# A change to a kernel

A Trainium2 kernel in Tile. Each change is traced through the code before it is run; then its result is given, and at the end why.

## The inputs

From the reference program:

~~~python
D_MODEL = 1024
BATCH = 1
SEQ = 1024
DEPTH = 1
N_Q_HEADS = 8
N_KV_HEADS = 2
HEAD_DIM = 64
WINDOW = 128
ATTN_BLOCK = WINDOW
ROPE_THETA = 10000.0
MLSTM_HEADS = 4
MLSTM_HEAD_DIM = 128
MLSTM_CHUNK = 64
CONV_WIDTH = 4
D_FF = -(-8 * D_MODEL // (3 * 256)) * 256
NORM_EPS = 1e-6
ATTN_Q_WIDTH = N_Q_HEADS * HEAD_DIM
ATTN_KV_WIDTH = N_KV_HEADS * HEAD_DIM
MLSTM_WIDTH = MLSTM_HEADS * MLSTM_HEAD_DIM
IN_SPLIT_SIZES = (ATTN_Q_WIDTH, ATTN_KV_WIDTH, ATTN_KV_WIDTH,
                  MLSTM_WIDTH, MLSTM_WIDTH, MLSTM_WIDTH, MLSTM_WIDTH,
                  MLSTM_HEADS, MLSTM_HEADS, D_MODEL, D_MODEL)
IN_WIDTH = sum(IN_SPLIT_SIZES)
RET_HEADS = 8
DSA_HEADS = 8
RET_WIDTH = RET_HEADS * HEAD_DIM
DSA_WIDTH = DSA_HEADS * HEAD_DIM
MIX_WIDTH = RET_WIDTH + DSA_WIDTH
IDX_HEADS = 8
IDX_DIM = 64
TOPK_MAX = 256
RET_CHUNK = 128
Q_BLOCK = 128
D_FF_2 = 2816
CONV_WIDTH_2 = 3
EPS = 1e-6
_drawn_inputs = setup_inputs
def setup_inputs(seed=0):
    out = dict(first_inputs(seed))
    for name, value in second_inputs(seed + 1).items():
        if name != "x":
            out[name + "_2"] = value
    return out
def setup_inputs(seed=0):
    import zlib
    import numpy as np
    out = dict(_drawn_inputs(seed))
    spreads = {}
    factors = {'conv_b': 8.0,
     'attn_sinks': 7.722,
     'mix_norm_post_2': 4.027,
     'ffn_norm_pre_2': 3.753,
     'ffn_norm_post_2': 5.511,
     'conv_b_2': 7.57}
    for name, (base, spread) in spreads.items():
        noise = np.random.default_rng([zlib.crc32(name.encode()), seed]).standard_normal(out[name].shape)
        drawn = base * np.exp(spread * noise) if base else spread * noise
        out[name] = __import__('jax').numpy.asarray(drawn.astype(out[name].dtype))
    for name, factor in factors.items():
        out[name] = (out[name] * factor).astype(out[name].dtype)
    return out
~~~

## The kernel

This version passes the check below. Parts that the changes do not touch are left out, as marked.

~~~python
import itertools
import math
from contextlib import ExitStack
import numpy as np
import concourse.bass as bass
from concourse import mybir
F32 = mybir.dt.float32
F32R = mybir.dt.float32r
BF16 = mybir.dt.bfloat16
I32 = mybir.dt.int32
AF = mybir.ActivationFunctionType
ALU = mybir.AluOpType
AX = mybir.AxisListType
P = 128
S = 1024
D = 1024
NT = S // P
KT = D // P
NF = 22
EPS = 1e-6
HALF = 512
# ... lines 22 to 50 left out
    def at(self, lag, fn, early=False):
# ... lines 52 to 55 left out
class Builder:
    def __init__(self, tc, I, out, dbg=None):
        self.tc, self.nc, self.I, self.out, self.dbg = tc, tc.nc, I, out, dbg or {}
    def pool(self, es, name, bufs=1, space=None):
        kw = dict(name=name, bufs=bufs, reuse_waits="tile")
        if space is not None:
            kw["space"] = space
        return es.enter_context(self.tc.tile_pool(**kw))
    def setup(self, es):
        nc = self.nc
        self.big = self.pool(es, "big", 3)
        self.wp = self.pool(es, "wp")
        self.cp = self.pool(es, "cp")
        self.rows = self.pool(es, "rows", 3)
        self.psp = es.enter_context(self.tc.tile_pool(name="psp", bufs=8, space=bass.MemoryType.PSUM))
        self.dram = es.enter_context(self.tc.tile_pool(name="dram", bufs=1, space=bass.MemoryType.DRAM))
        self.ident = self.cp.tile([P, P], F32, name="ident")
        nc.sync.dma_start(self.ident, self.I["ident"])
        self.cols = self.cp.tile([P, NCOLS], F32, name="cols")
        nc.sync.dma_start(self.cols, self.I["cols"])
        self.ones = self.cp.tile([P, P], F32, name="ones")
        nc.vector.memset(self.ones, 1.0)
        self.ccol = self.cp.tile([P, KT], F32, name="ccol")
        nc.sync.dma_start(self.ccol, self.I["c"])
        self.mhalf = self.cp.tile([P, 8], F32, name="mhalf")
        nc.vector.memset(self.mhalf, -0.5)
        self.zeros = self.cp.tile([P, 8], F32, name="zeros")
        nc.vector.memset(self.zeros, 0.0)
    def ps(self):
        return self.psp.tile([P, 512], F32, tag="pa", bufs=3, name="pa")
    def pd(self):
        return self.psp.tile([P, 512], F32, tag="pd", bufs=4, name="pd")
    def bigtile(self, shape, dt):
        return self.big.tile(shape, dt, tag="big", name="big")
    def mm3(self, ps, lh, ll, rh, rl, start, stop):
        mm = self.nc.tensor.matmul
        mm(ps, lh, rh, start=start, stop=False)
        mm(ps, lh, rl, start=False, stop=False)
        mm(ps, ll, rh, start=False, stop=stop)
    def row(self, src):
        t = self.rows.tile([P, D], F32, tag="row", name="row")
        self.nc.sync.dma_start(t, src.partition_broadcast(P))
        return t
    def rstd(self, pool, ssum, n, width, eps=EPS):
        nc = self.nc
        v = pool.tile([P, width], F32, tag="rs_v", bufs=8, name="rs_v")
        nc.vector.tensor_scalar(v, ssum, 1.0 / n, eps, op0=ALU.mult, op1=ALU.add)
        r = pool.tile([P, width], F32, tag="rs_r", bufs=8, name="rs_r")
        nc.gpsimd.tensor_tensor(out=r, in0=v, in1=self.mhalf[:, :width], op=ALU.pow)
        return r
    def transpose_split(self, x, tbl, big, kt0, nkt):
        nc = self.nc
        for g in range(0, nkt, 4):
            ps = self.ps()
            for k in range(4):
                nc.tensor.transpose(ps[:, k * P : (k + 1) * P], x[:, (g + k) * P : (g + k + 1) * P], self.ident)
            src = ps.rearrange("p (k t) -> p k t", k=4)
            hi, lo = (big[:, i, kt0 + g : kt0 + g + 4, tbl * P : (tbl + 1) * P] for i in range(2))
            nc.scalar.activation(hi, src, AF.Copy)
            nc.vector.tensor_sub(lo, src, hi.bitcast(F32))
    def dense(self, pool, bigs, held, w0, names, x_src, x_mid, x_dst, rows, rows2, conv, ahead=None):
        nc = self.nc
        steps = Steps()
        W = {("o", i): w for i, w in enumerate(w0)}
        src = lambda kind, i: self.I["wu"][UNITS[names.get(kind, kind)] + i]
        grow, arow, shift = rows
        mid, nxt = [], []
        def fetch(kind, i, lags, **kw):
            W[kind, i] = self.weights_later(steps, src(kind, i), lags, **kw)
        def after(lag, fn):
            steps.at(math.ceil(lag), fn, early=lag != int(lag))
        def run(slots):
            for slot in slots:
                steps.run(early=True)
                slot()
                steps.run()
                steps.now += 1
        def load(tb, x):
            xin = pool.tile([P, D], F32, tag="xin", bufs=2, name="xin")
            nc.sync.dma_start(xin, x[tb * P : (tb + 1) * P, :])
            return xin
        def square(x, ss):
            junk = pool.tile([P, D], BF16, tag="junk", bufs=1, name="junk")
            nc.scalar.activation(junk[:, : x.shape[1]], x, AF.Square, accum_out=ss)
        def column(tag, width=1):
            return pool.tile([P, width], F32, tag=tag, bufs=8, name=tag)
        def residual(tb, y, r, xin, dst, row, shift, lags):
            ss = column("ss")
            def add():
                x = xin()
                nc.vector.scalar_tensor_tensor(x, y, r, x, op0=ALU.mult, op1=ALU.add)
                nc.sync.dma_start(dst[tb * P : (tb + 1) * P, :], x)
                if row is not None:
                    square(x, ss)
                    after(lags[1], lambda: scale(x, self.rstd(pool, ss, D, 1)))
            def scale(x, r2):
                def apply():
                    nc.vector.scalar_tensor_tensor(y, x, r2, row, op0=ALU.mult, op1=ALU.mult)
                    if shift is not None:
                        nc.gpsimd.tensor_tensor(out=y, in0=y, in1=shift, op=ALU.add)
                after(lags[2], apply)
            after(lags[0], add)
        def turn(x, tb, dst):
            if tb % 4 == 0:
                dst.append(self.bigtile([P, 2, KT, HALF], F32R))
            self.transpose_split(x[:, tb, :], tb % 4, dst[-1], 0, KT)
        mix = self.bigtile([P, NT, D], F32)
        sss = pool.tile([P, NT, 4], F32, name="mss")
        def part(u, tb, ps):
            c = slice(u * 256, (u + 1) * 256)
            nc.vector.tensor_mul(mix[:, tb, c], ps[:, :256], grow[:, c])
            square(ps[:, :256], sss[:, tb, u : u + 1])
        def proj(u, tb):
            def slot():
                part(u, tb, self.tok_major(bigs, tb, *W["o", u], 256))
                if u == 3:
                    xin = load(tb, x_src)
                    ss = column("ss")
                    nc.vector.reduce_sum(ss, sss[:, tb, :], axis=AX.X)
                    residual(tb, mix[:, tb, :], self.rstd(pool, ss, D, 1), lambda: xin, x_mid, arow, shift, (1, 1, 0.5))
                    if tb == 3:
                        for i in range(4):
                            after(2 * i + 0.5, lambda t=i: turn(mix, t, mid))
                    if tb == 7:
                        for i in range(4):
                            after((i if shift is None else 2 * i) + 0.5, lambda t=4 + i: turn(mix, t, mid))
            return slot
        def hid_tile(shape):
            return pool.tile(shape, F32R, tag="hid", bufs=3 if conv else 4, name="hid")
        for tb, ps in held.items():
            part(0, tb, ps)
        first = [tb for tb in (5, 6, 7, 0, 1, 2, 3, 4) if tb not in held] if held else list(range(NT))
        slots = [(0, tb) for tb in first] + [(1, tb) for tb in range(NT)]
        slots += [(2, 0), (2, 1), (3, 0), (3, 1)] + [(u, tb) for tb in range(2, NT) for u in (2, 3)]
        calls = {(1, 0): lambda: fetch("o", 2, (1, 2, 3, 4)), (1, 5): lambda: fetch("o", 3, (3, 3, 4, 4)),
                 (3, 1): lambda: fetch("gu", 0, (4, 5, 6, 7), dst=hid_tile), (2, 6): lambda: fetch("gu", 1, (4, 5, 6, 7))}
        if ("o", 1) not in W:
            calls[0, 0] = lambda: fetch("o", 1, range(4, 8))
        run([(lambda s=s: (calls.get(s, int)(), proj(*s)())) for s in slots])
        hidden, acc = {}, []
        rows2 = rows2()
        def gate_up(f):
            w = W["gu", f]
            prev, pss, cs = [None, None], {}, {}
            def convolve(h, j, ps):
                col = j * NF + f
                wc = [self.cols[:, C_CONV2W + i * 2 * NF + col : C_CONV2W + i * 2 * NF + col + 1] for i in range(3)]
                bc = self.cols[:, C_CONV2B + col : C_CONV2B + col + 1]
                raw = pool.tile([P, 2 + HALF], F32, tag=f"raw{j}", bufs=2, name="craw")
                if h == 0:
                    nc.gpsimd.memset(raw[:, 0:2], 0.0)
                else:
                    nc.gpsimd.tensor_copy(raw[:, 0:2], prev[j][:, HALF : HALF + 2])
                prev[j] = raw
                nc.scalar.activation(raw[:, 2:], ps, AF.Copy)
                cv = cs[j] = pool.tile([P, HALF], F32, tag=f"cv{j}", bufs=2, name="cv")
                nc.scalar.activation(cv, ps, AF.Identity, scale=wc[2], bias=bc)
                nc.vector.scalar_tensor_tensor(cv, raw[:, 1 : 1 + HALF], wc[1], cv, op0=ALU.mult, op1=ALU.add)
                nc.vector.scalar_tensor_tensor(cv, raw[:, 0:HALF], wc[0], cv, op0=ALU.mult, op1=ALU.add)
            def product(h):
# ... lines 216 to 218 left out
                g, u = (cs[0], cs[1]) if conv else (pss[0], pss[1])
# ... lines 220 to 223 left out
                nc.gpsimd.tensor_tensor(out=lo, in0=sg, in1=hi.bitcast(F32), op=ALU.subtract)
            def slot(h, j, half):
# ... lines 226 to 230 left out
                if half:
                    if conv:
# ... lines 233 to 236 left out
        def down(gs, tb, c):
            if not acc:
                acc.append(self.bigtile([P, NT, D], F32))
# ... lines 240 to 242 left out
            for n, f in enumerate(fs):
                w = W["dn", f // 2]
                cw = slice(f % 2 * D + c * 512, f % 2 * D + (c + 1) * 512)
# ... lines 246 to 249 left out
            else:
                nc.vector.tensor_add(a, a, ps)
        def both(gs, tb):
            for c in range(2):
                down(gs, tb, c)
        def finish(tb, xin, row):
            a = acc[0][:, tb, :]
            ss = column("ss")
            square(a, ss)
            def scale():
                r = self.rstd(pool, ss, D, 1)
                nc.gpsimd.tensor_tensor(out=a, in0=a, in1=rows2[0], op=ALU.mult)
                residual(tb, a, r, xin, x_dst, row, None, (1, 1, 1))
            after(1, scale)
        def units(seq, nxt_unit):
            for i, (kind, n) in enumerate(seq):
                slots = gate_up(n) if kind == "gu" else [lambda tb=tb: both((n,), tb) for tb in range(NT)]
                if (kind, n) != ("gu", 0):
                    fetch(*(seq + [nxt_unit])[i + 1], range(4, 8))
                run(slots)
        seq, ready = [], 0
        G = NF // 2
        for g in range(G - 1 if ahead is None else G - 2):
            n = min(NF, 2 * g + 3)
            seq += [("gu", f) for f in range(ready, n)] + [("dn", g)]
            ready = n
        seq += [("gu", f) for f in range(ready, NF)]
        if not conv:
            a, b = gate_up(0), gate_up(1)
            run(a[:4] + b[:4] + a[4:])
            fetch("gu", 2, range(4))
            run(b[4:])
            seq = seq[2:]
        units(seq, ("dn", G - 1 if ahead is None else G - 2))
        if ahead is None:
            g = G - 1
            xs = self.bigtile([P, NT, D], F32)
            for tb in range(NT):
                nc.sync.dma_start(xs[:, tb, :], x_mid[tb * P : (tb + 1) * P, :])
            halves = [slice(c * 512, (c + 1) * 512) for c in range(2)]
            ready = []
            def store(tb, y, r, parts):
                x = xs[:, tb, :]
                for h in parts:
                    nc.vector.scalar_tensor_tensor(x[:, h], y[:, h], r, x[:, h], op0=ALU.mult, op1=ALU.add)
                    nc.sync.dma_start(x_dst[tb * P : (tb + 1) * P, h], x[:, h])
            def slot(tb):
                ss, st = column("ss2", 2), column("ss")
                y = pool.tile([P, D], F32, tag="xin", bufs=2, name="yout")
                for c, h in enumerate(halves):
                    down((g,), tb, c)
                    a = acc[0][:, tb, h]
                    square(a, ss[:, c : c + 1])
                    nc.gpsimd.tensor_tensor(out=y[:, h], in0=a, in1=rows2[0][:, h], op=ALU.mult)
                if ready:
                    store(*ready.pop(), [slice(0, D)])
                nc.vector.tensor_add(st, ss[:, 0:1], ss[:, 1:2])
                ready.append((tb, y, self.rstd(pool, st, D, 1)))
            run([lambda tb=tb: slot(tb) for tb in range(NT)])
            store(*ready.pop(), halves)
            return None, None
        g = (G - 2, G - 1)
        (unit, then), fn = ahead
        def end(tb):
            xin = []
            steps.at(1, lambda: xin.append(load(tb, x_mid)), early=True)
            finish(tb, lambda: xin[0], rows2[1])
            after(5.5, lambda: turn(acc[0], tb, nxt))
        def merged(tb, c):
            down(g, tb, c)
            if c:
                end(tb)
# ... lines 322 to 337 stand in the diff
    def column_sums(self, acc):
        pss = [self.pd() for _ in range(2)]
        for k in range(KT):
            self.nc.tensor.matmul(pss[k // 4][:, k % 4 * P : (k % 4 + 1) * P], acc[:, k * P : (k + 1) * P], self.ones, start=True, stop=True)
        return pss
    def ada_rest(self, j):
        nc = self.nc
        tile = lambda: self.rows.tile([P, D], F32, tag="row", name="row")
        g = (R_GPOSTM, None, R_GPREF, R_GPOSTF)[j]
        c0 = D * (2 + j)
        acc = tile()
        nc.gpsimd.memset(acc, 0.0)
        nc.sync.dma_start(acc[0:1, :], self.I["b_ada"][:, c0 : c0 + D])
        raws = []
        for k in range(KT + 1):
            if k < KT:
                raws.append(tile())
                nc.sync.dma_start(raws[k], self.I["w_ada"][k * P : (k + 1) * P, c0 : c0 + D])
            if k:
                nc.vector.scalar_tensor_tensor(acc, raws[k - 1], self.ccol[:, k - 1 : k], acc, op0=ALU.mult, op1=ALU.add)
                yield
        if g is not None:
            gv = tile()
            nc.sync.dma_start(gv[0:1, :], self.I["rowvecs"][g : g + 1, :])
        for c in range(2):
            cs = slice(c * 512, (c + 1) * 512)
            ps = self.pd()
            nc.tensor.matmul(ps, self.ones, acc[:, cs], start=True, stop=True)
            if g is None:
                nc.vector.tensor_copy(acc[0:1, cs], ps[0:1, :])
            else:
                nc.vector.scalar_tensor_tensor(acc[0:1, cs], ps[0:1, :], 1.0 if j == 2 else 0.0, gv[0:1, cs], op0=ALU.add, op1=ALU.mult)
            yield
        nc.sync.dma_start(self.modrow[j : j + 1, :], acc[0:1, :])
    def first_norm(self, pool, gp):
        nc, I = self.nc, self.I
        xt = self.bigtile([P, KT, S], F32)
        stg = [self.bigtile([P, 4, 2048], F32) for _ in range(2)]
        acc = pool.tile([P, 2048], F32, name="ada_acc")
        ss = pool.tile([P, NT], F32, name="n1_ss")
        eps = pool.tile([P, 1], F32, name="n1_eps")
        nc.gpsimd.memset(eps, EPS)
        nc.gpsimd.memset(acc, 0.0)
        xs = []
        ada = lambda k: nc.sync.dma_start(stg[k // 4][:, k % 4, :], I["w_ada"][k * P : (k + 1) * P, 0:2048])
        for tb in range(NT):
            xin = pool.tile([P, D], F32, tag="xin", bufs=6, name="xin")
            nc.sync.dma_start(xin, I["x"][tb * P : (tb + 1) * P, :])
            xs.append(xin)
            if tb == 5:
                self.load_rope(gp)
                nc.sync.dma_start(acc[0:1, :], I["b_ada"][:, 0:2048])
            if tb >= 5:
                ada(tb - 5)
        for k in range(3, KT):
            ada(k)
        def stat(tb):
            junk = pool.tile([P, D], BF16, tag="junk", bufs=1, name="junk")
            m = ss[:, tb : tb + 1]
            nc.scalar.activation(junk, xs[tb], AF.Square, scale=D ** -0.5, accum_out=m)
            nc.gpsimd.tensor_tensor(out=m, in0=m, in1=eps, op=ALU.add)
            nc.gpsimd.tensor_tensor(out=m, in0=m, in1=self.mhalf[:, 0:1], op=ALU.pow)
        def scale(tb):
            nc.scalar.activation(xs[tb], xs[tb], AF.Copy, scale=ss[:, tb : tb + 1])
        def turn(tb):
            for g in range(2):
                ps = self.ps()
                for k in range(4):
                    kt = g * 4 + k
                    nc.tensor.transpose(ps[:, k * P : (k + 1) * P], xs[tb][:, kt * P : (kt + 1) * P], self.ident)
                nc.scalar.activation(xt[:, g * 4 : g * 4 + 4, tb * P : (tb + 1) * P], ps.rearrange("p (k t) -> p k t", k=4), AF.Copy)
        pipeline(NT, [stat, scale, turn])
        rope_rest = self.rope_tables(pool)
        halves = [slice(0, D), slice(D, 2 * D)]
        for k in range(KT):
            for c in halves if k == KT - 1 else (slice(0, 2 * D),):
                nc.vector.scalar_tensor_tensor(acc[:, c], stg[k // 4][:, k % 4, c], self.ccol[:, k : k + 1], acc[:, c], op0=ALU.mult, op1=ALU.add)
        ab = gp.tile([P, 2, KT], F32, name="n1_ab")
        for i in range(2):
            pss = self.column_sums(acc[:, halves[i]])
            for q, ps in enumerate(pss):
                c = slice(q * 4, q * 4 + 4)
                src = ps.rearrange("p (k t) -> p k t", k=4)[:, :, 0]
                if i == 0:
                    nc.vector.tensor_copy(ab[:, 1, c], src)
                else:
                    nc.vector.scalar_tensor_tensor(ab[:, 0, c], src, 1.0, self.cols[:, C_GPREM + q * 4 : C_GPREM + q * 4 + 4], op0=ALU.add, op1=ALU.mult)
        rope_rest()
        return xt, ab
    def modulate(self, xt, ab, big, h, k):
        nc = self.nc
        src = xt[:, k, h * HALF : (h + 1) * HALF]
        a, b = ab[:, 0, k : k + 1], ab[:, 1, k : k + 1]
        nc.vector.tensor_scalar(src, src, a, b, op0=ALU.mult, op1=ALU.add)
        hi = big[:, 0, k, :]
        nc.scalar.activation(hi, src, AF.Copy)
        return lambda: nc.vector.tensor_tensor(out=big[:, 1, k, :], in0=src, in1=hi.bitcast(F32), op=ALU.subtract)
    def tok_major(self, bigs, tb, wh, wl, n):
        big, tok = bigs[tb // 4], slice(tb % 4 * P, (tb % 4 + 1) * P)
        ps = self.pd()
        for k in range(KT):
            w = slice(k * n, (k + 1) * n)
            self.mm3(ps[:, :n], big[:, 0, k, tok], big[:, 1, k, tok], wh[:, w], wl[:, w], k == 0, k == KT - 1)
        return ps
    def weights_later(self, steps, src, lags, n=2048, lo_engine=None, dst=None):
        nc = self.nc
        raw = self.wp.tile([P, n], F32, tag="raw", bufs=1, name="raw")
        nc.sync.dma_start(raw, src)
        w = []
        m = n // len(lags)
        def piece(i):
            if i == 0:
                for tag in ("whi", "wlo"):
# ... lines 451 to 457 stand in the diff
    def t1k(self, name):
        return self.mx.tile([P, 256], F32, tag="t1k", bufs=self.rings[0], name=name)
    def t2k(self, name, dt=F32):
        return self.mx.tile([P, 512], dt, tag="t2k", bufs=self.rings[1], name=name)
    def rotate(self, src, heads, tb):
        nc = self.nc
        n = heads * 64
        cos, sin = self.cos[:, tb, :], self.sin[:, tb, :]
        a, b = self.t1k("ra")[:, :n], self.t1k("rb")[:, :n]
        sv, av, bv = (x.rearrange("p (h d) -> p h d", d=64) for x in (src, a, b))
        nc.vector.tensor_tensor(out=av, in0=sv, in1=cos[:, None, :].to_broadcast([P, heads, 64]), op=ALU.mult)
        for o, i in ((0, 32), (32, 0)):
            nc.vector.tensor_tensor(
                out=bv[:, :, o : o + 32], in0=sv[:, :, i : i + 32],
                in1=sin[:, None, o : o + 32].to_broadcast([P, heads, 32]), op=ALU.mult)
        nc.gpsimd.tensor_tensor(out=a, in0=a, in1=b, op=ALU.add)
        return a
    def split_keys(self, k, st):
        nc = self.nc
        v = st.rearrange("p (h v e d) -> p h v e d", h=2, v=2, e=2)
        kv = k.rearrange("p (h d) -> p h d", h=2)[:, :, None, :].to_broadcast([P, 2, 2, 64])
        nc.scalar.activation(v[:, :, 0], kv, AF.Copy)
        nc.gpsimd.tensor_tensor(out=v[:, :, 1], in0=kv, in1=v[:, :, 0].bitcast(F32), op=ALU.subtract)
    def stack_keys(self, st, dsts, tb, ps):
        nc = self.nc
        for i in range(4):
            nc.tensor.transpose(ps[:, i * P : (i + 1) * P], st[:, i * P : (i + 1) * P].bitcast(F32), self.ident)
        for h, dst in enumerate(dsts):
            nc.scalar.activation(
                dst[:, :, tb * P : (tb + 1) * P], ps[:, h * 256 : (h + 1) * 256].rearrange("p (v t) -> p v t", t=P), AF.Copy)
    def split_heads(self, src):
        nc = self.nc
        st = self.t2k("qs", F32R)
        v = st.rearrange("p (h v d) -> p h v d", h=4, v=2)
        sv = src.rearrange("p (h d) -> p h d", d=64)
        nc.scalar.activation(v[:, :, 0, :], sv, AF.Copy)
        nc.gpsimd.tensor_tensor(out=v[:, :, 1, :], in0=sv, in1=v[:, :, 0, :].bitcast(F32), op=ALU.subtract)
        return st
    def stack_heads(self, st, dst, dve=False):
        nc = self.nc
        ps = self.ps()
        for h in range(4):
            nc.tensor.transpose(ps[:, h * P : (h + 1) * P], st[:, h * P : (h + 1) * P].bitcast(F32), self.ident)
        if dve:
            nc.vector.tensor_copy(dst, ps)
        else:
            nc.scalar.activation(dst, ps, AF.Copy)
    def load_rope(self, pool):
        self.posi = pool.tile([P, NT], I32, name="posi")
        self.nc.sync.dma_start(self.posi, self.I["pos"])
        self.inv = pool.tile([P, 32], F32, name="inv")
        self.nc.sync.dma_start(self.inv, self.I["inv_freq"].partition_broadcast(P))
    def rope_tables(self, tmp):
        nc = self.nc
        pos = tmp.tile([P, NT], F32, name="posf")
        nc.vector.tensor_copy(pos, self.posi)
        inv = self.inv
        r = tmp.tile([P, NT, 32], F32, name="rang")
        k = tmp.tile([P, NT, 32], F32, name="rk")
        nc.vector.tensor_tensor(
            out=r, in0=pos[:, :, None].to_broadcast([P, NT, 32]), in1=inv[:, None, :].to_broadcast([P, NT, 32]), op=ALU.mult)
        for scale in (4096.0, 1.0):
            nc.vector.tensor_scalar(k, r, 1.0 / (2 * math.pi * scale), MAGIC, op0=ALU.mult, op1=ALU.add)
            nc.vector.tensor_scalar(k, k, MAGIC, None, op0=ALU.subtract)
            for piece in TWO_PI:
                nc.vector.scalar_tensor_tensor(r, k, -piece * scale, r, op0=ALU.mult, op1=ALU.add)
        cs = self.rows.tile([P, 2, NT, 64], F32, tag="row", name="cs1")
        cos, sin = cs[:, 0], cs[:, 1]
        lim = 3.1415925
        c = tmp.tile([P, NT, 32], F32, name="rc")
        nc.vector.tensor_scalar(c, r, math.pi / 2, None, op0=ALU.add)
        nc.vector.tensor_scalar(k, c, math.pi, -2 * math.pi, op0=ALU.is_gt, op1=ALU.mult)
# ... lines 530 to 549 left out
    def swa_unit(self, steps, g, kt, va):
        nc = self.nc
        sink, nsink = self.sinks[:, g * 4 : (g + 1) * 4], self.nsinks[:, g * 4 : (g + 1) * 4]
        def project(tb, ps):
# ... lines 554 to 562 left out
            def scores():
                keys = slice((tb + 1 - nk) * P, (tb + 1) * P)
                nm = self.mx.tile([P, 4], F32, tag="sw_nm", bufs=3, name="sw_nm")
                den = it["den"] = self.mx.tile([P, 4], F32, tag="sw_den", bufs=4, name="sw_den")
# ... lines 567 to 581 left out
                es = self.mx.tile([P, 4], F32, tag="sw_es", bufs=3, name="sw_es")
# ... lines 583 to 622 left out
    def mlstm_gates(self, gates, pool):
# ... lines 624 to 627 left out
        for kind, dst in enumerate((ig, f)):
# ... lines 629 to 644 left out
        nc.vector.scalar_tensor_tensor(f, f, 0.0, e, op0=ALU.min, op1=ALU.subtract)
# ... lines 646 to 691 left out
    def mlstm_units(self, pool, p):
# ... lines 693 to 697 left out
        def conv(w, j, h, ps):
            ft = w * 4 + 2 * p + j
            wc = [self.cols[:, C_CONVW + i * 8 + ft : C_CONVW + i * 8 + ft + 1] for i in range(4)]
            raw = self.mx.tile([P, 3 + HALF], F32, tag="craw", bufs=2, name="craw")
            if h == 0:
                nc.gpsimd.memset(raw[:, 0:3], 0.0)
            else:
                nc.gpsimd.tensor_copy(raw[:, 0:3], prev[w, j][:, HALF : HALF + 3])
            prev[w, j] = raw
            nc.scalar.activation(raw[:, 3:], ps, AF.Copy)
            cv = self.t2k("cv")
            nc.scalar.activation(cv, ps, AF.Identity, scale=wc[3], bias=self.cols[:, C_CONVB + ft : C_CONVB + ft + 1])
            for i in (2, 1, 0):
                nc.vector.scalar_tensor_tensor(cv, raw[:, i : i + HALF], wc[i], cv, op0=ALU.mult, op1=ALU.add)
# ... lines 712 to 722 left out
        return st, conv, values, ogate
    def mlstm_pair(self, steps, pool, p, st):
# ... lines 725 to 797 left out
        def finish(h, c):
# ... lines 799 to 803 left out
            for j in range(2):
                nc.vector.tensor_scalar(y[:, j * P : (j + 1) * P], num[:, c, j, 0:128], mv[:, c, j, 0:1], fac[:, c, j : j + 1],
                                        op0=ALU.subtract, op1=ALU.mult)
# ... lines 807 to 830 left out
    def merge_load(self, dst, src, k):
        nc = self.nc
        raw = self.rows.tile([P, S], F32, tag="row", name="yraw")
        nc.sync.dma_start(raw, src[:, k, :])
        nc.scalar.activation(dst[:, 0, k, :], raw, AF.Copy)
        nc.vector.tensor_sub(dst[:, 1, k, :], raw, dst[:, 0, k, :].bitcast(F32))
    def merge_unit(self, steps, out, u):
        nc = self.nc
        ts = {}
        def fetch(j, h):
            f, tok = 2 * u + j, slice(h * HALF, (h + 1) * HALF)
            ts[j, h] = []
            for b in range(2):
                tg = self.mx.tile([P, HALF], F32, tag=f"mtg{b}", bufs=3 - b, name="mtg")
                nc.sync.dma_start(tg, (self.tga, self.tgm)[b][:, f, tok])
                ts[j, h].append(tg)
        def part(j, h, b, ps):
            if (j, h) not in ts:
                fetch(j, h)
            tg, sm = ts[j, h][b], ts[j, h][0]
            nc.vector.scalar_tensor_tensor(tg, tg, 1.0, ps, op0=ALU.add, op1=ALU.mult)
            if b == 0:
                if (j, h) != (1, 1):
                    steps.at(1, lambda: fetch(j + (h == 1), 1 - h), early=True)
# ... lines 855 to 858 left out
            def split():
                hi = out[h][:, 0, f, :]
                nc.scalar.activation(hi, sm, AF.Copy, scale=0.5)
                nc.vector.scalar_tensor_tensor(out[h][:, 1, f, :], sm, 0.5, hi.bitcast(F32), op0=ALU.mult, op1=ALU.subtract)
# ... lines 863 to 865 left out
    def block1_mixer(self):
# ... lines 867 to 871 left out
        self.modrow = self.dram.tile([4, D], F32, name="modrow")
# ... lines 873 to 875 left out
        for p, gate in enumerate(("ga", "gm")):
# ... lines 877 to 889 left out
        with ExitStack() as es:
# ... lines 891 to 897 left out
            self.mx, self.rings = self.pool(es2, "mx1"), (6, 10)
# ... lines 899 to 913 left out
            for i in range(2 * KT):
# ... lines 915 to 918 left out
                if i == 6:
                    steps.now += 1
                    w2 = self.weights_later(steps, wu("qa", 0), (1, 2, 2, 3), lo_engine=nc.vector)
# ... lines 922 to 926 left out
                    pss = [self.pd() if h == 0 else self.psp.tile([P, 512], F32, tag="py", bufs=1, name="py") if q == 3 else self.ps() for q in range(4)]
# ... lines 928 to 938 left out
            for i, (name, u) in enumerate(seq):
# ... lines 940 to 953 left out
                elif name == "qa" or name[:4] == "pair" and u >= 2:
# ... lines 955 to 960 left out
                    else:
                        if u == 3:
                            p = int(name[4])
                            st, conv, values, ogate = self.mlstm_units(lambda: self.mls, p)
# ... lines 965 to 967 left out
                else:
                    if name[:4] == "pair":
                        fn, pace = (lambda j, h, ps: conv(u, j, h, ps)), 0.38
                    else:
                        if u == 0:
                            self.mlstm_pair(steps, self.mls, p, st)
                        if (name, u) == ("gm", 3):
                            assert not bg
                            es2.close()
                            self.mx, self.rings = self.pool(es2, "mg"), (0, 2)
                            ys = [self.bigtile([P, 2, 4, S], F32R), self.mx.tile([P, 2, 4, S], F32R, name="ysplit")]
# ... lines 979 to 994 left out
                if (name, u) == ("pair0", 3):
                    es2.close()
                    self.mx, self.rings = self.pool(es2, "mls"), (3, 10)
                    self.mls = self.mx
# ... lines 999 to 1008 left out
        nc, I = self.nc, self.I
# ... lines 1010 to 1030 left out
        nc, I = self.nc, self.I
# ... lines 1032 to 1079 left out
    def top_k(self, isc):
# ... lines 1081 to 1083 left out
        by_act = [i for i, tb in enumerate(tbs) if tb in TOPK_ACT]
        a0 = by_act[0]
        assert by_act == list(range(a0, n))
        tile = lambda name, dt=F32, w=n: self.mx.tile([P, w], dt, name=f"tk_{name}")
# ... lines 1088 to 1090 left out
        for i, tb in enumerate(tbs):
# ... lines 1092 to 1094 left out
        def count(f, i, op, out):
            w = (tbs[i] + 1) * P
            junk = self.mx.tile([P, S], BF16, tag="tk_junk", bufs=1, name="tk_junk")
            nc.vector.tensor_scalar(junk[:, :w], isc[tbs[i]], f[:, i : i + 1], 0.0, op0=op, op1=ALU.add, accum_out=out[:, i : i + 1])
        def signs(f, i):
            w = (tbs[i] + 1) * P
            junk = self.mx.tile([P, S], BF16, tag="tk_junka", bufs=1, name="tk_junka")
# ... lines 1102 to 1151 left out
        for i, tb in reversed(list(enumerate(tbs))):
# ... lines 1153 to 1169 left out
    def retention_units(self, steps, g):
# ... lines 1171 to 1176 left out
        gtab = self.mx.tile([P, 2, P], F32, tag="gtab", bufs=1, name="gtab")
# ... lines 1178 to 1213 left out
        def outputs(tb, gt, st):
# ... lines 1215 to 1240 left out
            ss = self.mx.tile([P, 4], F32, tag="rss", bufs=2, name="rss")
# ... lines 1242 to 1245 left out
            r = self.rstd(self.mx, ss, 16, 4, 4 * EPS)
# ... lines 1247 to 1263 left out
    def sparse_load(self, steps, k, qts, lags, dve=False):
        res = {}
        def load(tb, qt, lags):
            q, st = [], {}
            def fetch():
                q.append(self.rows.tile([P, 512], F32, tag="row", name="daq"))
                self.nc.sync.dma_start(q[0], self.aq[tb * P : (tb + 1) * P, :])
            def split(c):
                st[c] = self.split_heads(q[0][:, c * 256 : (c + 1) * 256])
            steps.at(lags[0], fetch)
# ... lines 1274 to 1276 left out
        for i, tb in enumerate((NT - 1 - k, k)):
# ... lines 1278 to 1280 left out
    def sparse_pair(self, steps, k, qts, sring, pring, isc, out):
# ... lines 1282 to 1285 left out
        def head(h):
            s = next(sring)
            den = self.mx.tile([P, 2], F32, tag="dden", bufs=4, name="dden")
            o = 0
            for i, tb in enumerate(tbs):
                n = (tb + 1) * P
                nm = None
                for c0, cn in self.chunks(n):
# ... lines 1294 to 1296 left out
                    mx = self.mx.tile([P, 1], F32, tag="dmx", bufs=8, name="dmx")
                    nc.vector.tensor_tensor_reduce(
                        out=s[:, o + c0 : o + c0 + cn], in0=ps[:, :cn], in1=isc[tb][:, c0 : c0 + cn], scale=-0.125,
                        scalar=-NEG if nm is None else nm, op0=ALU.add, op1=ALU.min, accum_out=mx)
                    nm = mx
# ... lines 1302 to 1307 left out
        def scale(s, den):
            nc.vector.reciprocal(den, den)
            o = 0
            for i, tb in enumerate(tbs):
# ... lines 1312 to 1314 left out
        def turn(h, s):
            pt = pts[h] = next(pring)
            for c, c0 in enumerate(range(0, NT + 1, 4)):
# ... lines 1318 to 1326 left out
        def values(j):
            if j == 0:
                for tb in tbs:
                    pos[tb] = self.psp.tile([P, 512], F32, tag="py", bufs=1, name="py") if tb == tbs[0] else self.pd()
# ... lines 1331 to 1337 left out
            if j == 3:
                for lag, tb in enumerate(tbs):
# ... lines 1340 to 1347 left out
    def block2_mixer(self, bigs, w):
# ... lines 1349 to 1351 left out
        with ExitStack() as es:
            pool = self.pool(es, "b2")
            self.mx, self.rings = self.pool(es, "mx2"), (9, 4)
# ... lines 1355 to 1379 left out
            for i, (name, g) in enumerate(units):
# ... lines 1381 to 1388 left out
                else:
                    if name == "rq":
                        ret = self.retention_units(steps, g)
                    fn = ret[name]
                nxt = units[i + 1] if i + 1 < len(units) else ("wout2", 0)
                w2 = self.weights_later(steps, wu(*nxt), range(m - 4, m))
                for tb in tbs:
                    if name == "aq" and tb == 3:
                        topk = self.top_k(isc)
                    if (name, g) == ("rg", 1) and tb == 2:
                        out = [self.bigtile([P, 2, KT, HALF], F32R)]
                        load = lambda k, lags: self.sparse_load(steps, k, [out[k // 2][:, i, k % 2 * 2 : k % 2 * 2 + 2, :] for i in range(2)], lags, k > 0)
                        qts = load(0, ((1, 2, 4, 3, 5), (2, 3, 5, 5, 7)))
                    steps.run(early=True)
                    if topk:
                        quota += TOPK_PACE.get((name, g), 1)
                        while quota >= 1:
                            next(topk, None)
                            quota -= 1
                    fn(tb, self.tok_major(bigs, tb, *w, 256))
                    steps.run()
                    steps.now += 1
                w = w2
            for _ in topk:
                pass
            sb = self.bigtile([P, 8 * S], F32)
            sring, pring = (itertools.cycle([sb[:, i * 1152 : (i + 1) * 1152] for i in r]) for r in (range(4), range(4, 7)))
            out.append(self.bigtile([P, 2, KT, HALF], F32R))
            def ret_part(i, eng):
                h, kt = divmod(i, 4)
                raw = self.rows.tile([P, HALF], F32, tag="row", name="rraw")
                nc.sync.dma_start(raw, self.ret[:, kt, h * HALF : (h + 1) * HALF])
                hi = out[h][:, 0, kt, :]
                nc.scalar.activation(hi, raw, AF.Copy)
                eng.tensor_tensor(out=out[h][:, 1, kt, :], in0=raw, in1=hi.bitcast(F32), op=ALU.subtract)
            for k in range(NT // 2):
                head = self.sparse_pair(steps, k, qts, sring, pring, isc, out)
                for h in range(8):
                    if h == 0 and k < NT // 2 - 1:
                        nxt = load(k + 1, ((0, 1, 3, 5, 7), (3, 4, 6, 8, 10)))
                    if (k, h) == (0, 2):
                        w2 = self.weights_later(steps, wu("wout2", 1), range(4, 8))
                    steps.run(early=True)
                    head(h)
                    steps.run()
                    if k and h in (0, 7):
                        ret_part(2 * k - 2 + h // 7, nc.gpsimd)
                    steps.now += 1
                qts = nxt
            for i in (6, 7):
                ret_part(i, nc.vector)
            held = {}
            while steps.due:
                steps.run(early=True)
                if len(held) < 3:
                    held[len(held)] = self.tok_major(out, len(held), *w, 256)
                steps.run()
                steps.now += 1
        return out, held, (w, w2)
    def run(self):
        I = self.I
        vec = lambda i: self.row(I["rowvecs"][i : i + 1, :])
        mod = lambda i: self.row(self.modrow[i : i + 1, :])
        with ExitStack() as es:
            self.setup(es)
            x1 = self.dram.tile([S, D], F32, name="x1_d")
            x2 = self.dram.tile([S, D], F32, name="x2_d")
            x3 = self.dram.tile([S, D], F32, name="x3_d")
            self.aq = self.dram.tile([S, 512], F32, name="aq_d")
            ET = mybir.EngineType
            es.enter_context(self.tc.manual_schedule(engines={ET.PE, ET.DVE, ET.Activation, ET.Pool}))
            bigs, w0 = self.block1_mixer()
            with ExitStack() as es2:
                pool = self.pool(es2, "of1")
                def queries(tb, ps):
                    if tb == 0:
                        self.mx, self.rings = pool, (6, 0)
                        cs = self.rows.tile([P, 2, NT, 64], F32, tag="row", name="cs2")
                        self.nc.sync.dma_start(cs, I["cossin2"])
                        self.cos, self.sin = cs[:, 0], cs[:, 1]
                    self.sparse_queries(0)(tb, ps)
                bigs, w0 = self.dense(pool, bigs, {}, w0, {"o": "wout", "gu": "gu", "dn": "dn"}, I["x"], x1, x2, (mod(0), mod(2), mod(1)),
                                      lambda: (mod(3), vec(R_MPRE2)), False, ((("aq", 0), ("kx", 0)), queries))
            bigs, held, w0 = self.block2_mixer(bigs, w0)
            with ExitStack() as es2:
                pool = self.pool(es2, "of2")
                self.dense(pool, bigs, held, w0, {"o": "wout2", "gu": "gu2", "dn": "dn2"}, x2, x3, self.out,
                           (vec(R_MPOST2), vec(R_FPRE2), None), lambda: (vec(R_FPOST2), None), True)
INV_FREQ = (np.float64(10000.0) ** (-np.arange(32) / 32.0)).astype(np.float32)
def _unit(w, cols):
    w = w[:, cols]
    return np.ascontiguousarray(w.reshape(-1, P, w.shape[1]).transpose(1, 0, 2)).reshape(P, -1)
def _pairs(w, n, width=256):
    return [_unit(w, slice(i * width, (i + 1) * width)) for i in range(n)]
def _gate_up(g, u):
    return [_unit(np.concatenate([g[:, i * P : (i + 1) * P], u[:, i * P : (i + 1) * P]], 1), slice(None)) for i in range(NF)]
def _down(w):
    return [_unit(w[i * 256 : (i + 1) * 256], slice(None)) for i in range(NF // 2)]
def _unit_table():
    t, n = {}, 0
    for name, count in (("qa", 2), ("pair0", 4), ("pair1", 4), ("ga", 4), ("gm", 4), ("br", 4), ("wout", 4), ("gu", NF),
                        ("dn", NF // 2), ("kx", 1), ("iq", 2), ("aq", 2), ("rq", 2), ("rk", 2), ("rv", 2), ("rg", 2),
                        ("wout2", 4), ("gu2", NF), ("dn2", NF // 2)):
        t[name] = n
        n += count
    return t
UNITS = _unit_table()
def host_arrays(inp):
    a = {k: np.asarray(v) for k, v in inp.items()}
    f = np.float32
    groups = []
    def add(name, units):
        assert UNITS[name] == sum(len(g) for g in groups)
        groups.append(units)
    w = a["w_in"][0]
    add("qa", _pairs(w[:, 0:512], 2))
    for p in range(2):
        add(f"pair{p}", [_unit(w, slice(768 + j * 512 + p * 256, 768 + j * 512 + (p + 1) * 256)) for j in range(4)])
    add("ga", _pairs(w[:, 2824:3848], 4))
    add("gm", _pairs(w[:, 3848:4872], 4))
    wa, wm = a["w_branch_attn"][0], a["w_branch_mlstm"][0]
    add("br", [np.concatenate([x, y], 1) for x, y in zip(_pairs(wa, 4), _pairs(wm, 4))])
    add("wout", _pairs(a["w_out"][0], 4))
    add("gu", _gate_up(a["w_ffn_gate"][0], a["w_ffn_up"][0]))
    add("dn", _down(a["w_ffn_down"][0]))
    w2 = a["w_in_2"][0]
    kx = np.concatenate([w2[:, 3200:3264], w2[:, 2560:2624], w2[:, 3264:3272], w2[:, 2624:2688], np.zeros((D, 56), f)], 1)
    add("kx", [_unit(kx, slice(None))])
    add("iq", _pairs(w2[:, 2688:3200], 2))
    add("aq", _pairs(w2[:, 2048:2560], 2))
    for j, n in enumerate(("rq", "rk", "rv", "rg")):
        add(n, _pairs(w2[:, j * 512 : (j + 1) * 512], 2))
    add("wout2", _pairs(a["w_out_2"][0], 4))
    wup = a["w_up_2"][0]
    add("gu2", _gate_up(wup[:, : NF * P], wup[:, NF * P :]))
    add("dn2", _down(a["w_down_2"][0]))
    o = {}
    o["wu"] = np.stack([u for g in groups for u in g])
    o["wu0"] = _unit(np.concatenate([w[:, 512:768], w[:, 2816:2824]], 1), slice(None))
    o["x"] = a["x"][0]
    o["rowvecs"] = np.concatenate(
        [a["b_ada"][0].reshape(6, D)]
        + [a[k] for k in ("g_pre_mix", "g_post_mix", "g_pre_ffn", "g_post_ffn",
                          "mix_norm_pre_2", "mix_norm_post_2", "ffn_norm_pre_2", "ffn_norm_post_2")], 0)
    tocol = lambda v: np.ascontiguousarray(v.reshape(-1, P).T)
    o["cols"] = np.concatenate([tocol(a["conv_w_2"][0]), tocol(a["conv_b_2"][0]),
                                tocol(a["conv_w"][0]), tocol(a["conv_b"][0]), tocol(a["mlstm_norm_w"][0]), tocol(a["g_pre_mix"][0])], 1)
    o["c"] = np.ascontiguousarray(a["c"][0].reshape(KT, P).T)
    o["w_ada"], o["b_ada"] = a["w_ada"][0], a["b_ada"]
    o["pos"] = np.ascontiguousarray(a["positions"][0].reshape(NT, P).T)
    o["b_if"], o["sinks"] = a["b_if"], a["attn_sinks"]
    o["inv_freq"] = INV_FREQ[None]
# ... lines 1541 to 1563 left out
def kernel(**inputs):
# ... lines 1565 to 1572 left out
    out = nc.dram_tensor("out_0", (S, D), F32, kind="ExternalOutput").ap()
# ... lines 1574 to 1576 left out
    return r.results[0]["out_0"].reshape(1, S, D)
~~~

## The check

Each version is built for the chip and then run in the instruction-level simulator with its race detector on. The run must end, and the outputs must be finite and agree with the reference within bounds. A version can fail by a data race, a semaphore race, a deadlock, NaN or inf, wrong values, a read of memory that it has not written, or a refusal by the build. The simulator fills memory that was never written with NaN and refuses most reads of bytes that still belong to an earlier tile. Tile gives a tile its slot at its first write; tiles of one tag take their slots in the order in which the code first writes them, while other ready work may be reordered; a deadlock over slots is found when the kernel is built.

## Change 1, to the kernel above

~~~diff
--- before.py
+++ after.py
@@ -322,16 +322,18 @@
         def second(tb):
             both(g[1:], tb)
             end(tb)
-        n = 5
+        n = 4
         slots = [lambda tb=tb: both(g[:1], tb) for tb in range(n, NT)]
         slots += [lambda tb=tb, c=c: merged(tb, c) for tb in range(n) for c in range(2)]
         lead = [lambda tb=tb: fn(tb, self.tok_major(nxt, tb, *W[unit], 256)) for tb in range(NT)]
-        for i, tb in enumerate(range(n, NT)):
-            slots += [lambda tb=tb: second(tb), lead[i]]
-        slots += lead[NT - n :]
-        k = NT - n + 2 * n
-        at = {0: lambda: fetch("dn", G - 1, (1, 2, 2, 3)), 4: lambda: fetch(*unit, (k - 4, k - 4, k - 3, k - 3)),
-              k + 3: lambda: fetch(*then, range(4, 8))}
+        k = len(slots)
+        slots += [lambda tb=tb: second(tb) for tb in range(n, NT)]
+        for i in range(3):
+            slots.insert(k + 2 + 2 * i, lead[i])
+        slots += lead[3:]
+        at = {0: lambda: fetch("dn", G - 1, (1, 2, 2, 3)),
+              5: lambda: fetch(*unit, (k - 5, k - 5, k - 4, k - 4), lo_engine=lambda i: nc.vector if i % 2 else nc.gpsimd),
+              k + 4: lambda: fetch(*then, range(4, 8))}
         run([(lambda i=i, s=s: (at.get(i, int)(), s())) for i, s in enumerate(slots)])
         assert not steps.due
         return nxt, W[then]
@@ -451,7 +453,8 @@
                     w.append(dst([P, n]) if dst else self.wp.tile([P, n], F32R, tag=tag, bufs=2, name=tag))
             c = slice(i * m, (i + 1) * m)
             nc.scalar.activation(w[0][:, c], raw[:, c], AF.Copy)
-            (lo_engine or nc.gpsimd).tensor_tensor(out=w[1][:, c], in0=raw[:, c], in1=w[0][:, c].bitcast(F32), op=ALU.subtract)
+            eng = lo_engine(i) if callable(lo_engine) else lo_engine or nc.gpsimd
+            eng.tensor_tensor(out=w[1][:, c], in0=raw[:, c], in1=w[0][:, c].bitcast(F32), op=ALU.subtract)
         for i, lag in enumerate(lags):
             steps.at(lag, lambda i=i: piece(i), early=True)
         return w
~~~

### Trace

1. The hunks, in order.
   - `n = 5` becomes `n = 4`. This changes the split between the single-`dn` slots and the merged slots in the tail of `dense`. It touches `acc`, the PSUM tag `pd`, and the tags `xin`, `ss`, `rs_v`, `rs_r`.
   - The interleave of `second(tb)` and `lead[i]` is rebuilt with `slots.insert`. It touches `nxt` (tag `big`, 3 slots) and the order of all later steps.
   - The table `at` moves the fetch of `unit` from slot 4 to slot 5 and the fetch of `then` to `k + 4`. It touches `raw` (1 slot) and `whi`/`wlo` (2 slots each).
   - `weights_later` accepts a callable `lo_engine`, so pieces of `wlo` alternate between Pool and DVE.

2. The new slot list, by hand. `both(g[:1], tb)` for tb 4..7 fills 0..3. `merged(tb, c)` for tb 0..3 fills 4..11, so `k = len(slots)` is 12. `second(4..7)` goes to 12..15. The insert at 14 gives `lead[0]` at 14 and moves second(6) to 15 and second(7) to 16. The insert at 16 puts `lead[1]` there and second(7) at 17. The insert at 18 appends `lead[2]`. `lead[3:]` fills 19..23. Total 24. Every `down` runs for each tb with f of G-2 and of G-1, so no product is missing or doubled.

3. Does each `lead` follow its `turn`? `end(tb)` runs at slots 5, 7, 9, 11 for tb 0..3 and 12, 13, 15, 17 for tb 4..7. `after(5.5, ...)` is lag 6, early, so the turns come before slots 11, 13, 15, 17, 18, 19, 21, 23. The leads are at 14, 16, 18, 19, 20, 21, 22, 23. The tightest is tb 7, whose turn is early at 23 and whose lead is slot 23 itself. The turn is emitted first, because `steps.run(early=True)` precedes `slot()`. This closes.

4. Weight slots. The `unit` fetch at 5 has lags (7, 7, 8, 8), so its pieces run before slots 12, 12, 13, 13. Its `whi`/`wlo` take the slot of `dn` G-2, last read in `merged(3, 1)` at slot 11. `W[unit]` is full by 13 and first read at 14. The `raw` of `dn` G-1 has its last piece at 3, before the reload at 5. The fetch of `then` at 16 has pieces at 20..23, and `dn` G-1 is last read by second(7) at 17. The last piece and the last turn are early at 23, so `assert not steps.due` sees nothing left over from these.

5. The callable engine. `lambda i: nc.vector if i % 2 else nc.gpsimd` receives the piece index. `nc` is a local of `dense`, and `fetch` forwards `**kw`. The operands are SBUF only: F32 `raw`, the F32 view of `w[0]`, and F32R output. Pool never meets PSUM here. The columns `c` of different pieces are disjoint. The DVE piece reads the `w[0]` piece that ACT writes just before it, so Tile has the dependency. The other caller passes `nc.vector` itself, which takes the `or` branch if an engine object is not callable. Nothing printed gives it a call form.

6. Ring `xin`, `bufs=2`. Three ends now fall in consecutive slots, 11, 12 and 13 (tb 3, 4, 5). Before the change the ends were at 4, 6, 8, 10, 12, 13, 15, 17, with only one adjacent pair. The life of one `xin` tile for an end at slot s is as follows.
   - `steps.at(1, lambda: xin.append(load(tb, x_mid)), early=True)`: load before slot s+1.
   - `after(1, scale)` in `finish`: after slot s+1. It calls `residual(..., (1, 1, 1))`.
   - `add`: after slot s+2, reading and writing `x`.
   - `scale(x, r2)`: after slot s+3. It queues `apply` with lag 1.
   - `apply`: after slot s+4, with `scalar_tensor_tensor(y, x, r2, row, ...)`, the last read of `x`.

   `row` is `rows2[1]`, which is `vec(R_MPRE2)` in this call, so `apply` does exist.

7. Does the third load find a slot in time? tb 3 loads at 12 and has its `apply` after 15. tb 4 loads at 13 (into tb 2's slot, whose `apply` is after 13) and has its `apply` after 16. tb 5 loads at 14, when both slots belong to tb 3 and tb 4. Its DMA must therefore wait for `apply(3)`, after slot 15 at the earliest. `add(5)`, which needs that DMA, is also after slot 15. The old numbers were tb 3 `apply` after 14 and tb 5 `add` after 15, one slot apart. The order within the tie now decides.

8. The tie, traced through registrations. During the body of slot 13, `end(5)` registers `finish`'s `scale(5)` for 14. After that body, the run at 13 executes `add(3)`, which registers `scale(3)` for 14. In registration order, the run at 14 executes `scale(5)` first, which registers `add(5)` for 15, and then `scale(3)`, which registers `apply(3)` for 15. The run at 15 therefore emits `add(5)` before `apply(3)`. The body of `Steps` is left out. Were it last-in-first-out throughout, the run at 14 would register `apply(3)` first, and the run at 15 would again take `add(5)` first. Both uniform orders agree.

9. Can the engine escape that order? `add(5)` and `apply(3)` are both `nc.vector.scalar_tensor_tensor`. DVE is among the engines of `manual_schedule(engines={ET.PE, ET.DVE, ET.Activation, ET.Pool})`, so its instructions keep emission order. The Trainium skill's TensorE page also calls DVE strict FIFO. The cycle is: `add(5)` waits for the load of tb 5; that load waits for the slot of `xin` tb 3; the slot is released only after `apply(3)`; and `apply(3)` stands behind `add(5)` on DVE. Using tb 4's slot instead would wait for `apply(4)`, later still. The load is on the sync queue, and no reordering there frees a slot.

10. The remaining rings, briefly. For tb 6, `add` is after 17 and tb 4's `apply` is after 16, so it would pass. Tags `ss`, `rs_v` and `rs_r` have 8 slots and at most a few live. `nxt[1]` first writes at 18 into a slot of `mid`, which only the finished `gate_up` reads. The `pd` tiles of `down` are drained by earlier DVE adds. No other fault appears.

11. Weighing. The arithmetic, the weight slots and the alternating engine all close. The slot cycle on `xin` with two buffers holds on every schedule that keeps DVE in emitted order; only an unusual tie rule in the omitted `Steps` could avoid it. The forecast is a slot deadlock around tb 5 in the tail of the first `dense`, found when the kernel is built.

Verdict before the run: it deadlocks (chance of passing: 6 in 100).

### Result

The version deadlocked.

~~~text
DeadlockException: Deadlock detected!
Tile raw_12450 (needed by I-12451, InstDMACopy from kernel.py::447) is waiting for a slot of tag 'raw' (without tag= or offset=, a tile's tag is its name) of pool 'wp' (bufs=1); all of that tag's slots are held by raw_12059.
Tile xin_11965 (needed by I-11966, InstDMACopy from kernel.py::135) is waiting for a slot of tag 'xin' (without tag= or offset=, a tile's tag is its name) of pool 'of1' (bufs=2); all of that tag's slots are held by xin_11884, xin_11933.
If the tiles on a line above must be live at the same time, raise bufs= for their tag or give some of them another tag.
  line 1577, in kernel: with tile.TileContext(nc) as tc:
~~~

## Trying a fix

Steps 7 to 9 found this fault. The second line shows it: `xin_11965` is tb 5's tile, and `xin_11884` and `xin_11933` are those of tb 3 and 4. Ends of tb and tb+2 need three slots between their numbers, so tb 5's end moves to slot 14.

~~~diff
--- before.py
+++ after.py
@@ -330,5 +330,5 @@
         slots += [lambda tb=tb: second(tb) for tb in range(n, NT)]
         for i in range(3):
-            slots.insert(k + 2 + 2 * i, lead[i])
+            slots.insert(k + (1, 4, 6)[i], lead[i])
         slots += lead[3:]
         at = {0: lambda: fetch("dn", G - 1, (1, 2, 2, 3)),
~~~

The ends become 5, 7, 9, 11, 12, 14, 15, 17, so each `apply` precedes the `add` two blocks later by one step. The leads stand at 13, 16 and 18 to 23. The new tight spot is `lead[0]` at 13, whose last weight pieces are emitted early in that slot. The turns of tb 5 and 6 come at 20 and 21, before their leads at 21 and 22. No buffer is added; a second, hidden fault is the main risk. Chance of passing: 89 in 100.

The patched version passed the check.

The pass bears out that wider spacing of the ends clears the deadlock; it does not show DVE's order by itself, and the patched version was not run on a chip. The patch cures the fault for the check. It gives up one slot between the last `unit` weight pieces and `lead[0]`. "by one step" is false for two pairs: tb 0 and 2, and tb 1 and 3, have two steps. A third `xin` buffer in `load` is another place, space permitting.

## Why change 1 failed

A ring of n tiles that are released in the order of their first writes, as the `xin` tiles here, serves an in-order engine only if that engine's last use of a tile is queued before its first use of the tile n places later. The lags in `end`, `finish` and `residual` give the distances, `bufs=2` in `load` gives n, and DVE keeping emitted order is read from the engine list of `manual_schedule`, whose body is not printed. With `n = 5` the closest ends two blocks apart were three slots apart, which left one step.

On a chip. The build stops while the instructions are being ordered, so no program exists and nothing reaches a chip.

The trace in hindsight. Step 7 decided it by finding the tie; step 9 closed the cycle on DVE. Step 8 rested on the left-out body of `Steps`, though both uniform orders it tried agree, and step 9 rested on `manual_schedule` keeping emitted order. The results are consistent with both. Step 10's "drained by earlier DVE adds" and step 2's product count lean on left-out lines. The `raw` line of the message is not explained by the trace: both its tiles are numbered after `xin_11965`, and the patch, which moves no fetch, clears it too, so it follows from the `xin` stall. No second fault was named, and none showed. The patched version keeps the callable `lo_engine` and the moved fetches, so its pass settles the doubts about them for the check.

To carry over. When a change to a software pipeline's slot order brings stages closer together, write load, first use and last use of each ring tile per trip, and check that no use of a new tile stands, in a queue kept in order, ahead of the last use that frees its slot or of work for which that last use waits.
